# A change to a kernel

A Trainium2 kernel in raw Bass. Each change is traced through the code before it is run; then its result is given, and at the end why.

## The inputs

From the reference program:

~~~python
D_MODEL = 1024
BATCH = 1
SEQ = 512
DEPTH = 1
DEC_BATCH = 1
DEC_SEQ = 64
PAST_LEN = 256
CHUNK = 64
Q_BLOCK = 128
N_MEM = 256
FOX_HEADS = 8
FOX_HEAD_DIM = 64
FOX_WIDTH = FOX_HEADS * FOX_HEAD_DIM
MLA_HEADS = 8
MLA_NOPE_DIM = 64
MLA_ROPE_DIM = 32
MLA_V_DIM = 64
MLA_WIDTH = MLA_HEADS * MLA_V_DIM
MLA_Q_RANK = 384
MLA_KV_RANK = 256
MIX_WIDTH = FOX_WIDTH + MLA_WIDTH
MEM_HEADS = 4
MEM_HEAD_DIM = 128
MEM_WIDTH = MEM_HEADS * MEM_HEAD_DIM
D_FF = -(-8 * D_MODEL // (3 * 256)) * 256
ROPE_THETA = 10000.0
RMS_EPS = 1e-6
FORGET_BIAS_INIT = 3.0
FOX_SCALE = FOX_HEAD_DIM ** -0.5
MLA_SCALE = (MLA_NOPE_DIM + MLA_ROPE_DIM) ** -0.5
MEM_SCALE = MEM_HEAD_DIM ** -0.5
IN_SPLITS = (FOX_WIDTH, FOX_WIDTH, FOX_WIDTH, FOX_HEADS, MLA_Q_RANK, MLA_KV_RANK, MLA_ROPE_DIM)
IN_WIDTH = 3 * FOX_WIDTH + FOX_HEADS + MLA_Q_RANK + MLA_KV_RANK + MLA_ROPE_DIM
kernel_name = "hybrid_fox_mla_streaming_step"
~~~

The reference program's inputs, by name, type and shape:

~~~text
x_prompt: float32 [1, 512, 1024]
x_sample: float32 [1, 64, 1024]
mem_prompt: float32 [1, 256, 1024]
cache_fox_k: float32 [1, 1, 256, 8, 64]
cache_fox_v: float32 [1, 1, 256, 8, 64]
cache_fox_logf: float32 [1, 1, 256, 8]
cache_mla_ckv: float32 [1, 1, 256, 256]
cache_mla_kr: float32 [1, 1, 256, 32]
cache_mem_k: float32 [1, 1, 256, 4, 128]
cache_mem_v: float32 [1, 1, 256, 4, 128]
g_mix: float32 [1, 1024]
w_in: float32 [1, 1024, 2216]
b_f: float32 [1, 8]
g_cq: float32 [1, 384]
w_uq: float32 [1, 384, 768]
g_ckv: float32 [1, 256]
w_ukv: float32 [1, 256, 1024]
g_fox_out: float32 [1, 512]
g_mla_out: float32 [1, 512]
w_o: float32 [1, 1024, 1024]
g_mem_src: float32 [1, 1024]
w_mk: float32 [1, 1024, 512]
w_mv: float32 [1, 1024, 512]
g_mem: float32 [1, 1024]
w_mq: float32 [1, 1024, 512]
w_mo: float32 [1, 512, 1024]
g_ffn: float32 [1, 1024]
w_gate: float32 [1, 1024, 2816]
w_up: float32 [1, 1024, 2816]
w_down: float32 [1, 2816, 1024]
g_final: float32 [1024]
~~~

## The kernel

This version passes the check below. Parts that the changes do not touch are left out, as marked.

~~~python
from contextlib import ExitStack
import numpy as np
import concourse.bass as bass
from concourse import mybir
F32 = mybir.dt.float32
F32R = mybir.dt.float32r
BF16 = mybir.dt.bfloat16
ALU = mybir.AluOpType
ACT = mybir.ActivationFunctionType
AX = mybir.AxisListType.X
D = 1024
TP, TS = 512, 64
T = TP + TS
HT = T // 2
PAST = 256
NK = TP + PAST + TS
# ... lines 17 to 19 left out
NM, MH, MD = 256, 4, 128
FF = 2816
KT = D // 128
FT = FF // 128
TT = 5
# ... lines 25 to 34 left out
B_WOF, B_MK, B_WOM, B_MV, B_MQ = (25, 26, 28, 30), (27, 29, 31, 33), (32, 34, 36, 38), (35, 37, 39, 41), (40, 42, 43, 44)
B_MO = 45
B_FRONT = 49
# ... lines 38 to 43 stand in the diff
UQ_AT = (25, 34, 38, 48, 50, 56, 64, 70)
KP_AT = (30, 40, 54, 60)
V_AT = ((27, 32, 33, 42, 43, 44, 45), (52, 53, 58, 62, 63, 66, 67))
# ... lines 47 to 57 left out
G_MIX, G_CQ, G_CKV, G_OUT, G_MEM, G_FFN, G_FIN, G_SRC, G_BF = 0, 8, 11, 13, 21, 29, 37, 45, 53
# ... lines 59 to 62 left out
S_LSD, S_LRC = S_SUM, S_SUM + 10
def tok(tt):
    return 128 if tt < 4 else TS
def build(nc, i_, o_, cum_dram):
# ... lines 67 to 75 left out
    ident, c = place("ident", [128, 128], F32, c)
    identb, c = place("identb", [128, 128], BF16, c)
    maskb, c = place("maskb", [128, 2, 128], BF16, c)
    gains, c = place("gains", [128, 64], F32, c)
    small, c = place("small", [128, 96], F32, c)
    ones, c = place("ones", [128, 8], F32, c)
    rstd, c = place("rstd", [128, T], F32, c)
    sqbase = c
    sqacc, c = place("sqacc", [128, TT * 128], F32, c)
    tmpbase = c
    tmp2, c = place("tmp2", [128, 2, T], F32, c)
    hbase = c
    hhi, c = place("hhi", [128, KT, T], F32R, c)
    lobase = c
    hlo, c = place("hlo", [128, KT, T], F32R, c)
# ... lines 91 to 97 left out
    evt, _ = place("evt", [128, T], F32, fbase)
    tabk, _ = place("tabk", [128, T], F32, c)
    rb, c = place("rb", [128, TT, 2, 64], F32, c)
    krf, c2 = place("krf", [128, NK], F32, c)
    osum, _ = place("osum", [64, T], F32, c)
    lfk, _ = place("lfk", [8, NK], F32, c)
# ... lines 104 to 106 left out
    xs, _ = place("xs", [128, KT, T], F32, xbase)
    vst, _ = place("vst", [128, 7, 512], F32, xbase)
# ... lines 109 to 114 left out
    xb, _ = place("xb", [128, KT, T], F32, xbase)
    mpt, c2 = place("mpt", [128, 1152], F32, xbase)
    mprobs, c2 = place("mprobs", [128, 5, 256], F32, c2)
    olof, _ = place("olof", [128, 8, T], F32, lobase)
    ncum, _ = place("ncum", [8, NK], F32, xbase + 14336)
    q1, q2, qf, k1, k2 = [], [], [], [], []
    c = rbase
    for p in range(4):
        t, c2 = place(f"q1{p}", [128, T], F32R, c)
        q1.append(t)
        t, _ = place(f"q2{p}", [128, T], F32R, c2)
# ... lines 126 to 134 left out
    fo, _ = place("fo", [128, 4, T], F32, vbase)
    va, _ = place("va", [128, 2, 7, 4, 64], F32, vbase + 14336)
# ... lines 137 to 141 left out
    ckvlo, _ = place("ckvlo", [128, 2, NK], F32R, c)
# ... lines 143 to 145 left out
    mstage, _ = place("mstage", [128, 2, 128], F32, rbase)
    bias, _ = place("bias", [8, 3, NK], F32R, rbase + 2 * rsize)
    qt, _ = place("qt", [128, T], F32, sqbase)
    kt, _ = place("kt", [128, NK], F32, tmpbase)
    xa, _ = place("xa", [128, KT, T], F32, cbase)
# ... lines 151 to 153 left out
    meml, _ = place("meml", [128, KT, NM], F32R, vbase)
    memf, _ = place("memf", [128, KT, NM], F32, vbase)
    msq, _ = place("msq", [128, KT, NM], F32, rbase + rsize)
    kmh, c2 = place("kmh", [128, MH, 512], F32R, rbase + rsize)
    kml, _ = place("kml", [128, MH, 512], F32R, c2)
# ... lines 159 to 163 left out
    mql, _ = place("mql", [128, MH, T], F32R, c2)
    mqf, c2 = place("mqf", [128, MH, T], F32, c2)
    assert c2 <= cbase
    molo, _ = place("molo", [128, MH, T], F32R, rbase)
# ... lines 168 to 170 left out
    hidlo, _ = place("hidlo", [128, FT, T], F32R, rbase)
# ... lines 172 to 176 left out
    for t in range(3):
        for k in range(4):
            a, _ = place(f"hidhi{4 * t + k}", [128, T], F32R, c + k * T * 4)
# ... lines 180 to 186 left out
    pp, c = place("pp", [128, 3, HT], F32, c)
    with ExitStack() as ctx:
        ps = ctx.enter_context(nc.psum_tensor("ps", [128, 8, 512], F32))
        flat = ps[:, :, :].rearrange("p a b -> p (a b)")
        def sem(name):
            return ctx.enter_context(nc.semaphore(name))
# ... lines 193 to 198 left out
        def f(ap):
            return ap.bitcast(F32)
# ... lines 201 to 208 left out
        z_load, z_hi, z_lo = sem("z_load"), sem("z_hi"), sem("z_lo")
# ... lines 210 to 212 left out
        s_x = [sem(f"x_tile{j}") for j in range(KT)]
        s_gain, s_c1, s_cv, s_clf = sem("s_gain"), sem("s_c1"), sem("s_cv"), sem("s_clf")
        s_init, s_mask, s_zero = sem("s_init"), sem("s_mask"), sem("s_zero")
        s_hhi, s_hlo, s_sq, s_acc = sem("s_hhi"), sem("s_hlo"), sem("s_sq"), sem("s_acc")
        s_gdone, s_cqhi, s_cqlo, s_cqsq, s_cqacc = (sem("s_gdone"), sem("s_cqhi"), sem("s_cqlo"), sem("s_cqsq"),
                                                    sem("s_cqacc"))
        n_col, n_sd, n_rc, n_row, n_rs, s_rc2 = (sem("n_col"), sem("n_sd"), sem("n_rc"), sem("n_row"), sem("n_rs"),
                                                 sem("s_rc2"))
        r_x, r_sq, r_acc, r_hi, r_lo = sem("r_x"), sem("r_sq"), sem("r_acc"), sem("r_hi"), sem("r_lo")
# ... lines 222 to 229 left out
        x_qhi, x_khi, x_qlo, x_klo = sem("x_qhi"), sem("x_khi"), sem("x_qlo"), sem("x_klo")
        x_qdup, x_kdup = sem("x_qdup"), sem("x_kdup")
        s_kst = [sem(f"s_kst{p}") for p in range(4)]
# ... lines 233 to 239 stand in the diff
        s_osq, s_oacc, s_ohi, s_olo = sem("s_osq"), sem("s_oacc"), sem("s_ohi"), sem("s_olo")
        s_frc, s_xa1 = sem("s_frc"), sem("s_xa1")
# ... lines 242 to 245 left out
        s_wmt = sem("s_wmt")
        s_mqev, s_mqhi, s_mqlo = sem("s_mqev"), sem("s_mqhi"), sem("s_mqlo")
# ... lines 248 to 254 stand in the diff
        s_y, s_yst, d_half = sem("s_y"), sem("s_yst"), sem("d_half")
        past = slice(T, NK)
        fox_k = i_["fox_k"].rearrange("p (k n) -> p k n", k=4)
        C1 = [(ident[:, :], i_["consts"][:, C_ID:C_ID + 128]),
              (mstage[:, :, :], i_["consts"][:, C_MASK:C_END].rearrange("p (a b) -> p a b", a=2)),
              (tabk[64:128, :], i_["consts"][64:128, C_TABK:C_TABK + T]),
              (tabq[:, :], i_["consts"][:, C_TABQ:C_TABQ + T]),
              (krf[64:128, past], i_["mla_kr"]),
              (ckvf[:, :, past], i_["mla_ckv"].rearrange("p (k n) -> p k n", k=2))]
        N_C1 = len(C1)
        block = ctx.enter_context(nc.Block())
        PAIR_QK = (3, 0, 1, 2, 3, 0, 1, 2)
        PAIR_WOM = (3, 0, 1, 3, 0, 1, 3, 0)
        PAIR_MQ = (3, 0, 2, 2)
        PAIR_MO = (2, 1, 0, 3, 2, 1, 0, 3)
        P_AT = (0, 128, 384, 768, 1280)
        def front(b, lo, k, n):
            return (wlo if lo else whi)[:, b % 3, 0:k * n].rearrange("p (k n) -> p k n", k=k)
        def ffw(b, lo, k, n):
            t = (wlo3 if lo else whi3)[:, 0:k * n] if b % 4 == 0 else (wlo if lo else whi)[:, b % 4 % 3, 0:k * n]
            return t.rearrange("p (k n) -> p k n", k=k)
        def w_operand(lo, j):
            if j < 2:
                return (wlo3 if lo else whi3)[:, 512 * j:512 * j + 512]
            return (wlo if lo else whi)[:, (1, 1, 2, 2, 0)[j - 2], 512 * (j % 2):512 * (j % 2) + 512]
# ... lines 280 to 282 left out
        x_high = slice(HT, T)
# ... lines 284 to 362 left out
        def _(pe):
# ... lines 364 to 368 left out
            def wide(pair, kn, w, x, first=True, last=True, k0=0, wait_k=None):
                for k in range(kn):
                    if wait_k is not None:
                        wait_k(k)
                    for half in range(2):
                        c = slice(half * HT, half * HT + HT)
                        mm = product(ps[:, 2 * pair + half, 0:HT], w(k), [t[:, k0 + k, c] for t in x],
                                     first and k == 0, last and k == kn - 1)
                return mm
            def columns(bank, source, tiles=TT, at=0):
                for tt in range(tiles):
                    mm = nc.tensor.matmul(ps[:, bank, at + tt:at + tt + 1], source[:, 128 * tt:128 * tt + 128], ones[:, 0:1],
                                          start=True, stop=True)
                return mm
            def spread(out, col, tiles):
                for tt in tiles:
                    n, at = tok(tt), 128 * (tt - tiles[0])
# ... lines 386 to 406 stand in the diff
                wide(pair, KT, lambda k: [front(b, lo, KT, 128)[:, k, :] for lo in (0, 1)], x1).then_inc(f_used[b % 3], 1)
            full(B_CQ2, 3)
            pe.wait_ge(s_acc, 7)
            pe.wait_ge(s_init, 1)
            pe.wait_ge(s_cqlo, 1)
            pe.wait_ge(s_cqsq, 1)
            columns(0, sqacc).then_inc(n_col, 1)
# ... lines 414 to 418 left out
            spread(rows2(0), small[:, S_RCM:S_RCM + 5], range(TT)).then_inc(n_row, 1)
# ... lines 420 to 422 left out
            pe.wait_ge(n_rs, 1)
# ... lines 424 to 427 left out
            for c in range(4):
# ... lines 429 to 437 left out
                if c == 0:
# ... lines 439 to 441 left out
                    columns(5, sqacc, at=5).then_inc(s_ccol, 1)
# ... lines 443 to 752 left out
            def memout(m, k0=0, k1=4):
                b, pair = B_MO + m // 2, PAIR_MO[m]
# ... lines 755 to 772 left out
                if k1 == 4:
                    mm.then_inc(f_used[b % 3] if m % 2 else s_gdone, 1)
# ... lines 775 to 795 left out
            memout(1, 3, 4)
            for m in range(2, 8):
                memout(m)
# ... lines 799 to 806 stand in the diff
                    if c == 1 and k == 4:
                        pe.wait_ge(n_rc, 5)
                        for tt in range(TT):
                            bank, at = (4 + tt, HT) if tt < 4 else (7, HT + 128)
                            mm = spread(ps[:, bank, at:512], small[:, S_RCC:S_RCC + 5], range(tt, tt + 1))
                        mm.then_inc(n_row, 1)
                    for half in range(2):
                        cc = slice(half * HT, half * HT + HT)
                        mm = product(ps[:, 2 * c + half, 0:HT], [ffw(c, lo, KT, 128)[:, k, :] for lo in (0, 1)],
                                     [t[:, k, cc] for t in x1], k == 0, k == KT - 1)
                mm.then_inc(g_used, 1)
                if c == 0:
                    pe.wait_ge(r_acc, 7 + 7)
                    pe.wait_ge(r_x, 8 + 8)
                    columns(7, sqacc, at=HT + 192).then_inc(n_col, 1)
            def seven(p):
                for j in range(7):
                    low_done(pe, j, p)
                    if p == (0, None):
                        if j in W_T:
                            pe.wait_ge(r_lo, W_T[j])
                        if j in (0, 2, 4):
                            pe.wait_ge((s_gr, s_hf, s_gr, s_hf)[j // 2], j // 4 + 1)
# ... lines 830 to 847 left out
            def down_part(n, k0, k1):
# ... lines 849 to 851 left out
                for k in range(k0, k1):
                    t = sum(DOWN_K[:c]) + k
                    if m == 0:
                        pe.wait_ge(s_hidlo, t + 1)
# ... lines 856 to 871 left out
            def last_columns(half):
                pe.wait_ge(r_acc, 14 + 8 + half)
                for n in range(3):
                    at = half * HT + 96 * n
                    mm = nc.tensor.matmul(ps[0:96, 4 + half, n:n + 1], sqacc[:, at:at + 96], ones[:, 0:1], start=True, stop=True)
                mm.then_inc(n_col, 1)
            def last_rows(half):
                pe.wait_ge(n_rc, 6 + half)
                for n in range(3):
                    at = S_LRC + 3 * half + n
                    mm = nc.tensor.transpose(ps[:, half, 96 * n:96 * n + 96], small[0:96, at:at + 1].to_broadcast([96, 128]),
                                             ident[0:96, 0:96])
                mm.then_inc(n_row, 1)
            pe.wait_ge(r_x, 16 + KT - 2)
            for half in range(2):
                cc = slice(half * HT, half * HT + HT)
                for c in range(3):
# ... lines 889 to 891 left out
                    for k in range(kn):
                        t = sum(DOWN_K[:c]) + k
                        mm = product(ps[:, 6 + half, 0:HT], [ffw(n, lo, kn, 128)[:, k, :] for lo in (0, 1)],
                                     [h_tile(t)[:, cc], hidlo[:, t, cc]], t == 0, t == FT - 1)
                        if half == 1 and t == 6:
                            last_columns(0)
                        elif half == 1 and t == 13:
                            last_rows(0)
                    if half == 1:
# ... lines 901 to 907 stand in the diff
            copy = ACT.Copy
            def activation(out, src, func=copy, **kw):
                return nc.scalar.activation(out, src, func, **kw)
            def split(b):
# ... lines 912 to 917 left out
            def deviation(out, src, n):
                return activation(out, src, ACT.Sqrt, bias=eps, scale=1.0 / n)
            act.wait_ge(z_load, 16)
# ... lines 921 to 928 stand in the diff
                if j in (1, 5):
                    split(1 + j // 4)
                if j == 1:
                    activation(sqacc[:, 0:T], xs[:, 0, :], ACT.Square).then_inc(s_sq, 1)
                elif j > 1:
                    need(act, s_acc, j - 3)
                    activation(tmp2[:, (j - 1) % 2, :], xs[:, j - 1, :], ACT.Square).then_inc(s_sq, 1)
            act.wait_ge(s_acc, 5)
            activation(tmp2[:, 1, :], xs[:, 7, :], ACT.Square).then_inc(s_sq, 1)
            split(3)
            split(4)
            act.wait_ge(s_gdone, 2)
            activation(halves(cqhi[:, 0, :]), two(0), scale=gains[:, G_CQ:G_CQ + 1]).then_inc(s_cqhi, 1)
            activation(halves(sq2[:, 0:T]), two(0), ACT.Square).then_inc(s_cqsq, 1)
            used(act, 3)
            activation(halves(cqhi[:, 1, :]), two(1), scale=gains[:, G_CQ + 1:G_CQ + 2]).then_inc(s_cqhi, 1)
            act.wait_ge(s_acc, 7)
            activation(halves(tmp2[:, 0, :]), two(1), ACT.Square).then_inc(s_cqsq, 1)
            split(5)
            act.wait_ge(n_col, 1)
            deviation(small[:, S_RCM:S_RCM + 5], ps[:, 0, 0:5], D).then_inc(n_sd, 1)
            used(act, B_CQ2)
            activation(halves(cqhi[:, 2, :]), two(3), scale=gains[:, G_CQ + 2:G_CQ + 3]).then_inc(s_cqhi, 1)
            activation(halves(tmp2[:, 1, :]), two(3), ACT.Square).then_inc(s_cqsq, 1)
            split(6)
            for j in range(2):
                used(act, B_CKV + j)
                activation(halves(ckvf[:, j, 0:T]), two((1, 3)[j])).then_inc(s_kvev, 1)
                if j == 0:
                    activation(halves(sqacc[:, 0:T]), two(1), ACT.Square).then_inc(s_kvsq, 1)
                    split(7)
                else:
                    act.wait_ge(s_cqacc, 1)
                    activation(halves(tmp2[:, 0, :]), two(3), ACT.Square).then_inc(s_kvsq, 1)
# ... lines 963 to 968 left out
            act.wait_ge(s_init, 2)
# ... lines 970 to 1264 left out
            def hid_high(t):
                act.wait_ge(g_used, G_END - 7 + (3 if t < 4 else 4 if t < 8 else 5 if t < 12 else 6 if t < 20 else 7))
                activation(h_tile(t), hidf[:, t, :]).then_inc(s_hidhi, 1)
# ... lines 1268 to 1293 left out
            for m in range(KT):
# ... lines 1295 to 1300 left out
                if m < KT - 1:
                    act.wait_ge(r_x, 16 + m + 1)
                    need(act, r_acc, 14 + m)
                    activation(tmp2[:, 0, :], xb[:, m, :], ACT.Square).then_inc(r_sq, 1)
            for half in range(2):
                cc = slice(half * HT, half * HT + HT)
                act.wait_ge(r_x, 16 + KT + half)
                act.wait_ge(r_acc, 14 + KT - 1)
                activation(tmp2[:, 0, cc], xb[:, KT - 1, cc], ACT.Square).then_inc(r_sq, 1)
# ... lines 1310 to 1315 stand in the diff
            def gain(g, j):
                return gains[:, g + j:g + j + 1]
            v.memset(ones[:, :], 1.0)
            v.memset(small[:, 1:96], 1.0)
            v.memset(sqacc[:, T:TT * 128], 1.0)
            v.memset(sq2[:, T:TT * 128], 1.0)
            v.memset(probs[0:TS, P_AT[4] + 320:P_AT[4] + 384], 0.0)
            v.memset(small[:, S_EPS:S_EPS + 1], EPS).then_inc(s_init, 1)
            def add_square(j):
                dve.wait_ge(s_sq, j + 1)
                need(dve, s_acc, j - 1)
                v.tensor_tensor(sqacc[:, 0:T], sqacc[:, 0:T], tmp2[:, j % 2, :], ALU.add).then_inc(s_acc, 1)
# ... lines 1328 to 1336 stand in the diff
            add_square(6)
            add_square(7)
            dve.wait_ge(s_hlo, KT)
            v.memset(vst[64:128, 6, :], 0.0).then_inc(s_init, 1)
            def cq_low(j, pair):
                dve.wait_ge(s_cqhi, j + 1)
                dve.wait_ge(s_cqsq, j + 1)
                v.scalar_tensor_tensor(halves(cqlo[:, j, :]), two(pair), gain(G_CQ, j), halves(f(cqhi[:, j, :])),
                                       ALU.mult, ALU.subtract).then_inc(s_cqlo, 1)
            def cq_add(j):
                dve.wait_ge(s_cqsq, j + 1)
                need(dve, s_cqacc, j - 1)
                v.tensor_tensor(sq2[:, 0:T], sq2[:, 0:T], tmp2[:, j - 1, :], ALU.add).then_inc(s_cqacc, 1)
# ... lines 1350 to 1356 left out
            v.tensor_tensor(small[:, S_RC2:S_RC2 + 5], rcm, rcm, ALU.mult).then_inc(s_rc2, 1)
            dve.wait_ge(s_c1, 16 * N_C1)
            v.tensor_copy(maskb[:, :, :], mstage[:, :, :])
            v.tensor_copy(identb[:, :], ident[:, :]).then_inc(s_mask, 1)
            cq_low(2, 3)
            cq_add(2)
            dve.wait_ge(n_row, 1)
            v.tensor_copy(rstd[:, :], rows2(0)).then_inc(n_rs, 1)
            dve.wait_ge(n_rs, 1)
            ta, tb = vst[64:96, 0:2, 0:HT], vst[64:96, 2:4, 0:HT]
            za, zb = tabk[0:8, :], ncum[:, 0:T]
            v.tensor_tensor(halves(za), two(2)[0:8], halves(rstd[0:8, :]), ALU.mult).then_inc(s_f, 1)
            v.tensor_tensor(tabk[64:128, :], tabk[64:128, :], rstd[64:128, :], ALU.mult).then_inc(s_kr, 1)
            dve.wait_ge(s_f, 1)
            v.tensor_scalar(za, za, gains[0:8, G_BF:G_BF + 1], None, ALU.add).then_inc(s_kr, 1)
            dve.wait_ge(s_kr, 1)
            v.tensor_tensor(ta, two(2)[64:96], halves(tabk[64:96, :]), ALU.mult).then_inc(s_krt, 1)
            v.tensor_tensor(tb, two(2)[96:128], halves(tabk[96:128, :]), ALU.mult).then_inc(s_krt, 1)
            dve.wait_ge(s_kr, 2)
            v.scalar_tensor_tensor(zb, za, -1.0, za, ALU.mult, ALU.min).then_inc(s_f, 1)
# ... lines 1377 to 1382 left out
            v.tensor_tensor(sqacc[:, 0:T], sqacc[:, 0:T], tmp2[:, 0, :], ALU.add).then_inc(s_kvacc, 1)
# ... lines 1384 to 1393 left out
            v.tensor_tensor(small[:, S_F10:S_F10 + 10].rearrange("p (a b) -> p a b", a=2), t10.rearrange("p (a b) -> p a b", a=2),
                            rcm.unsqueeze(1).to_broadcast([128, 2, 5]), ALU.mult).then_inc(s_lat, 1)
            dve.wait_ge(s_fe, 2)
            dve.wait_ge(s_f, 3)
            v.tensor_tensor(lfk[:, 0:T], za, zb, ALU.subtract).then_inc(s_lf, 1)
# ... lines 1399 to 1406 left out
            v.tensor_tensor_scan(ncum[:, TP:T], one.to_broadcast([8, TS]), lfk[:, TP:T], ncum[:, NK - 1:NK],
                                 ALU.mult, ALU.subtract).then_inc(s_ncum, 1)
# ... lines 1409 to 1445 left out
            for i in range(3):
                p, pair = i // 2, PAIR_QK[i]
# ... lines 1448 to 1638 left out
            def query_lo(h):
                dve.wait_ge(s_mqhi, h + 1)
                v.tensor_tensor(mql[:, h, :], mqf[:, h, :], f(mqh[:, h, :]), ALU.subtract).then_inc(s_mqlo, 1)
# ... lines 1642 to 1644 left out
            for s in range(5 * MH + 6):
# ... lines 1646 to 1662 left out
                if 1 <= s < 5 * MH + 1:
# ... lines 1664 to 1670 left out
                    v.tensor_scalar(mprobs[0:n, u, :], mprobs[0:n, u, :], small[0:n, to:to + 1], None, ALU.mult).then_inc(m_sc, 1)
                if s in (10, 15, 20, 25):
                    h = s // 5 - 2
                    dve.wait_ge(m_ohi, h + 1)
                    v.tensor_tensor(molo[:, h, :], rows2(6), f(mohi[:, h, :]), ALU.subtract).then_inc(m_olo, 1)
            def low3(m):
                dve.wait_ge(r_hi, 8 + m + 1)
                v.scalar_tensor_tensor(hlo[:, m, :], xb[:, m, :], gain(G_FFN, m), f(hhi[:, m, :]),
                                       ALU.mult, ALU.subtract).then_inc(r_lo, 1)
            for m in range(8):
                if m % 2:
                    used(dve, B_MO + m // 2)
                else:
                    dve.wait_ge(s_gdone, 7 + m // 2)
                v.tensor_tensor(halves(xb[:, m, :]), two(PAIR_MO[m]), halves(xa[:, m, :]), ALU.add).then_inc(r_x, 1)
# ... lines 1686 to 1691 left out
            def t_sum(n, a, b):
# ... lines 1693 to 1695 left out
                v.tensor_tensor(tf[:, n - 1, :, :], a, b, ALU.subtract).then_inc(t_f, 1)
            def t_rest(n):
                dve.wait_ge(r_hi, 16 + n + 1)
                v.tensor_tensor(t_lo[n], tf[:, T_OF[n] - 1, :, :], f(t_hi[n]), ALU.subtract).then_inc(r_lo, 1)
            gt, ut = tmp2[:, 0, :], tmp2[:, 1, :]
            def early_gate(t):
                dve.wait_ge(g_used, 2 * t + 1)
                v.tensor_tensor(halves(gt), two(2 * t), halves(rstd[:, :]), ALU.mult).then_inc(s_gr, 1)
            def early_hidden(t):
                dve.wait_ge(g_used, 2 * t + 2)
                dve.wait_ge(s_silu, t + 1)
                v.tensor_tensor(halves(hidf[:, t, :]), two(2 * t + 1), halves(gt), ALU.mult).then_inc(s_hf, 1)
                dve.wait_ge(s_hf, t + 1)
            def weight_sums(p):
                raw = w_raw(p)
                a11, a12, a21, a22 = raw[:, 0, 0:512], raw[:, 0, 512:1024], raw[:, 1, 0:512], raw[:, 1, 512:1024]
                if p[1] is None:
                    dve.wait_ge(w_load[p[0] % 2], 32 * (p[0] // 2 + 1))
                else:
# ... lines 1715 to 1717 left out
                    reach(dve, w_copy, -2, 3, p)
                    a21 = p_a21
                v.tensor_tensor(first_sum(p), a21, a22, ALU.add).then_inc(w_vec, 1)
                sums_done(dve, 0, p)
                v.tensor_tensor(ss[:, 1, :], first_sum(p), a11, ALU.subtract).then_inc(w_vec, 1)
                sums_done(dve, 1, p)
                v.tensor_tensor(ss[:, 2, :], a12, ss[:, 1, :], ALU.subtract).then_inc(w_vec, 1)
                v.tensor_tensor(ss[:, 3, :], a11, a21, ALU.subtract).then_inc(w_vec, 1)
            def op_rest(j, p):
                reach(dve, g_hi, 4 + j + 1, 7, p)
                src = first_sum(p) if j == 4 else ss[:, W_SUM[j], :]
                v.tensor_tensor(w_operand(1, j), src, f(w_operand(0, j)), ALU.subtract).then_inc(w_vec, 1)
            first = (0, None)
            dve.wait_ge(n_sd, 5)
            v.reciprocal(small[:, S_RCC:S_RCC + 5], small[:, S_COL:S_COL + 5]).then_inc(n_rc, 1)
            weight_sums(first)
            dve.wait_ge(n_row, 5)
            v.tensor_copy(rstd[:, 0:TP].rearrange("p (a b) -> p a b", a=4), ps[:, 4:8, HT:HT + 128])
            v.tensor_copy(rstd[:, TP:T], ps[:, 7, HT + 128:HT + 192]).then_inc(n_rs, 1)
            dve.wait_ge(n_rs, 5)
            early_gate(0)
            early_hidden(0)
            t_sum(1, hf[:, 0:4, x_high], hf[:, 0:4, x_low])
            t_sum(2, hf[:, 4:8, x_high], tf[:, 0, :, :])
            t_sum(3, hf[:, 4:8, x_high], hf[:, 0:4, x_high])
# ... lines 1743 to 1753 left out
            v.memset(sqacc[:, 0:T], 0.0).then_inc(s_init, 1)
# ... lines 1755 to 1759 left out
            def gate_low(p, q):
# ... lines 1761 to 1763 left out
                v.tensor_tensor(gt[:, x_low], ps[:, 1, 0:HT], pp[:, 0, :], ALU.add).then_inc(w_vec, 1)
            def second(p, q):
                reach(dve, g_used, 4 + 3, 7, q)
                v.tensor_tensor(pp[:, 1, :], ps[:, 2, 0:HT], pp[:, 0, :], ALU.add).then_inc(w_vec, 1)
            def third(p, q):
                reach(dve, g_used, 4 + 4, 7, q)
                own(p, V_U2)
                v.tensor_tensor(pp[:, 2, :], ps[:, 3, 0:HT], pp[:, 1, :], ALU.add).then_inc(w_vec, 1)
            def up_high(p, q):
                reach(dve, g_used, 4 + 5, 7, q)
                own(p, V_U3)
                v.tensor_tensor(ut[:, x_high], ps[:, 4, 0:HT], pp[:, 2, :], ALU.add).then_inc(w_vec, 1)
                v.tensor_tensor(gt[:, x_high], ps[:, 4, 0:HT], pp[:, 1, :], ALU.add).then_inc(w_vec, 1)
            def up_low(p, q):
                reach(dve, g_used, 4 + 6, 7, q)
                v.tensor_tensor(ut[:, x_low], ps[:, 5, 0:HT], pp[:, 2, :], ALU.add).then_inc(w_vec, 1)
            def hid_rest(t):
                dve.wait_ge(s_hidhi, t + 1)
                v.tensor_tensor(hidlo[:, t, :], hidf[:, t, :], f(h_tile(t)), ALU.subtract).then_inc(s_hidlo, 1)
            def hidden(p, q):
                reach(dve, g_used, 4 + 7, 7, q)
                own(p, V_U4)
                v.tensor_tensor(gt[:, x_high], ps[:, 1, 0:HT], gt[:, x_high], ALU.add).then_inc(w_vec, 1)
                own(p, V_G2)
                v.tensor_tensor(gt, gt, rstd[:, :], ALU.mult).then_inc(w_vec, 1)
# ... lines 1789 to 1795 left out
                v.tensor_tensor(hidf[:, t, :], gt, ut, ALU.mult).then_inc(w_vec, 1)
# ... lines 1797 to 1825 left out
            def residual(m, count, cols, src, scale):
                v.tensor_tensor(scale(ut[:, cols]), src, scale(rstd[:, cols]), ALU.mult).then_inc(s_dsc, 1)
                dve.wait_ge(s_dsc, count + 1)
                v.tensor_tensor(xb[:, m, cols], xb[:, m, cols], ut[:, cols], ALU.add).then_inc(r_x, 1)
            def squares(count, cols):
                dve.wait_ge(r_x, 16 + count + 1)
                dve.wait_ge(r_sq, 16 + count + 1)
                dve.wait_ge(s_init, 3)
                need(dve, r_acc, 14 + count)
                v.tensor_tensor(sqacc[:, cols], sqacc[:, cols], tmp2[:, 0, cols], ALU.add).then_inc(r_acc, 1)
            for m in range(KT - 1):
                dve.wait_ge(g_used, 4 + 7 * NW + (5 + m if m < 2 else 3 * m + 3))
                residual(m, m, slice(0, T), two(2 * (m % 2) + 1), halves)
                squares(m, slice(0, T))
            def reciprocals(half):
                dve.wait_ge(n_sd, 6 + half)
                v.reciprocal(small[0:96, S_LRC + 3 * half:S_LRC + 3 * half + 3], small[0:96, S_LSD + 3 * half:S_LSD + 3 * half + 3])\
                    .then_inc(n_rc, 1)
            def outputs(half, tiles):
                cc = slice(half * HT, half * HT + HT)
                dve.wait_ge(n_row, 6 + half)
                for j in tiles:
                    v.scalar_tensor_tensor(xb[:, j, cc], xb[:, j, cc], gain(G_FIN, j), ps[:, half, 0:HT], ALU.mult, ALU.mult)\
                        .then_inc(s_y, 1)
            dve.wait_ge(d_half, 1)
            residual(KT - 1, KT - 1, x_low, ps[:, 6, 0:HT], lambda a: a)
            squares(KT - 1, x_low)
            reciprocals(0)
# ... lines 1854 to 1864 stand in the diff
            def rest(b):
                n = BLOCK_COLS[b]
                pool.wait_ge(f_hi, b + 1)
                g.tensor_tensor(wlo[:, b % 3, 0:n], wraw[:, b % 2, 0:n], f(whi[:, b % 3, 0:n]), ALU.subtract).then_inc(f_lo, 1)
            pool.wait_ge(f_hi, 1)
            g.tensor_tensor(wlo[:, 0, 384:768], wraw[:, 0, 384:768], f(whi[:, 0, 384:768]), ALU.subtract).then_inc(f_lo, 1)
            for b in range(1, 11):
# ... lines 1872 to 1879 left out
                if b == 7:
                    pool.wait_ge(f_lo, b + 1)
                    pool.wait_ge(s_sq, KT)
                    pool.wait_ge(s_hlo, KT)
# ... lines 1884 to 1886 left out
            for j in range(2):
                pool.wait_ge(s_kvhi, j + 1)
                pool.wait_ge(s_kvst, 16)
                g.tensor_tensor(ckvlo[:, j, :], ckvf[:, j, :], f(ckvhi[:, j, :]), ALU.subtract).then_inc(s_kvlo, 1)
                rest(12 + j)
            def query_lo(c):
# ... lines 1893 to 1896 left out
                g.tensor_tensor(q1[c % 4][half_b(c), :], qt[a, :], f(q1[c % 4][a, :]), ALU.subtract).then_inc(x_qlo, 1)
                pool.wait_ge(x_qlo, c + 1)
            def key_lo(c):
# ... lines 1900 to 1903 left out
                g.tensor_tensor(k2[c % 4][a, :], kt[a, :], f(k1[c % 4][a, :]), ALU.subtract).then_inc(x_klo, 1)
# ... lines 1905 to 1918 left out
            for s in range(LAST + 1):
                if s in RB_BUILD:
                    p = RB_BUILD.index(s)
                    pool.wait_ge(s_ri, p + 1)
                    if p > 0:
                        pool.wait_ge(s_fdone, nth(RB_AT[p - 1] + 1) + 1)
                    g.tensor_copy(rb[:, :, :, :], small[:, S_RI[p % 2]:S_RI[p % 2] + 10].rearrange("p (u h) -> p u h", h=2)
                                  .unsqueeze(3).to_broadcast([128, TT, 2, 64])).then_inc(s_rb, 1)
# ... lines 1927 to 1936 left out
                if s in KR_AT:
# ... lines 1938 to 1943 left out
                    else:
                        pool.wait_ge(s_rb, {0: 2, 1: 3}[r])
                    g.tensor_copy(k1[r][64:128, :], krf[64:128, :]).then_inc(s_krc, 1)
                    pool.wait_ge(s_krc, 2 * r + 1)
                    g.tensor_tensor(k2[r][64:128, :], krf[64:128, :], f(k1[r][64:128, :]), ALU.subtract).then_inc(s_krc, 1)
                    pool.wait_ge(s_krc, 2 * r + 2)
                if s - 1 in HIGH_AT and s not in (HIGH_AT[0] + 1, HIGH_AT[4] + 1):
# ... lines 1951 to 1953 left out
                    g.tensor_tensor(sqacc[:, 0:T], sqacc[:, 0:T], tmp2[:, j % 2, :], ALU.add).then_inc(s_oacc, 1)
# ... lines 1955 to 1959 left out
            def memory_key_lo(m):
                pool.wait_ge(s_mkhi, m + 1)
                pool.wait_ge(s_mkst, 16)
                g.tensor_tensor(kml[:, m, :], kmf[:, m, :], f(kmh[:, m, :]), ALU.subtract).then_inc(s_mklo, 1)
# ... lines 1964 to 1979 left out
            def gained(m):
                pool.wait_ge(r_x, 8 + m + 1)
                g.tensor_scalar(hf[:, m, :], xb[:, m, :], gains[:, G_FFN + m:G_FFN + m + 1], None, ALU.mult).then_inc(x_hf, 1)
# ... lines 1983 to 1993 left out
            def op_low(j, p):
# ... lines 1995 to 1997 left out
                g.tensor_tensor(w_operand(1, j), src, f(w_operand(0, j)), ALU.subtract).then_inc(g_lo, 1)
# ... lines 1999 to 2005 left out
            step((NW - 1, None))
            for n in range(KT * len(DOWN_K)):
                w = DOWN_W[n]
# ... lines 2009 to 2014 stand in the diff
                need(sp, f_lo, b - 1)
                n = BLOCK_COLS[b]
                sp.dma_start(wraw[:, b % 2, 0:n], i_["w_front"][:, BLOCK_AT[b]:BLOCK_AT[b] + n]).then_inc(f_load[b % 2], 16)
            def x_tile(j, dst):
                sp.dma_start(dst[:, j, :], i_["x_t"][:, T * j:T * j + T]).then_inc(s_x[j], 16)
            def packed(name, k):
# ... lines 2021 to 2027 stand in the diff
            for j in range(2, 6):
                x_tile(j, xs)
            sp.wait_ge(z_lo, 1)
            load(2)
            x_tile(6, xs)
            x_tile(7, xs)
# ... lines 2034 to 2038 left out
            sp.wait_ge(s_init, 2)
# ... lines 2040 to 2044 left out
            sp.dma_start(lfk[:, T:NK], i_["fox_logf"]).then_inc(s_clf, 16)
# ... lines 2046 to 2136 left out
            for c in (2, 3):
                sp.wait_ge(g_lo, c - 1)
                ff_load(c, i_["w_ff"][:, WB * c:WB * c + WB])
            def pair_load(p):
                raw = w_raw(p)
                for c in range(2):
                    if p[1] is None:
                        src = i_["w_ff"][:, WB * (2 * p[0] + 4 + c):WB * (2 * p[0] + 5 + c)]
                    else:
                        src = i_["w_ff"][:, bass.ds(4 * WB * p[1] + WB * (2 * p[0] + 4 + c), WB)]
# ... lines 2147 to 2156 left out
            for n in range(KT * len(DOWN_K)):
                w = DOWN_W[n]
                if n in (0, 2):
                    sp.wait_ge(g_lo, 4 + 3 * (NW - 1 + n // 2))
                elif n >= 4:
                    sp.wait_ge(g_lo, 4 + 3 * NW + n - 3)
# ... lines 2163 to 2172 stand in the diff
                sp.wait_ge(s_kst[p], 16)
            sp.wait_ge(s_mkst, 16)
            sp.wait_ge(s_mvst, 16)
            sp.wait_ge(s_out, 32)
            sp.wait_ge(s_yst, 32 * KT)
def constants():
# ... lines 2179 to 2183 left out
    half = RD // 2
    inv = np.float32(10000.0) ** (-np.arange(half, dtype=np.float32) / np.float32(half))
    pos = np.concatenate([np.arange(TP), PAST + np.arange(TS)]).astype(np.float32)
    ang = pos[:, None] * inv[None, :]
    cos, sin = np.cos(ang).astype(np.float32), np.sin(ang).astype(np.float32)
    both = np.concatenate([cos, cos, -sin, sin], 1).T
# ... lines 2190 to 2227 left out
def down_blocks(down):
    cuts = [128 * sum(DOWN_K[:c]) for c in range(4)]
    order = [(m, c) for c in range(3) for m in range(2)] + [(m, c) for m in range(2, KT) for c in range(3)]
# ... lines 2231 to 2252 left out
    for at, gain in ((G_MIX, g_mix), (G_CQ, g_cq), (G_CKV, g_ckv), (G_OUT, g_fox_out), (G_OUT + 4, g_mla_out), (G_MEM, g_mem),
                     (G_FFN, g_ffn), (G_FIN, g_final), (G_SRC, g_mem_src)):
# ... lines 2255 to 2277 left out
def kernel(x_prompt, x_sample, mem_prompt, cache_fox_k, cache_fox_v, cache_fox_logf, cache_mla_ckv, cache_mla_kr,
# ... lines 2279 to 2286 left out
    i_ = {k: nc.dram_tensor(k, a.shape, F32, kind="ExternalInput").ap() for k, a in ins.items()}
# ... lines 2288 to 2292 left out
~~~

## The check

Each version is built for the chip and then run in the instruction-level simulator with its race detector on. The run must end, and the outputs must be finite and agree with the reference within bounds. A version can fail by a data race, a semaphore race, a deadlock, NaN or inf, wrong values, a read of memory that it has not written, or a refusal by the build. The simulator fills memory that was never written with NaN and refuses most reads of bytes that still belong to an earlier tile. The race detector takes semaphore waits and drains, with what follows from them, as order. Queue order serves between TensorE's matmuls and transposes, except in the row-tile case below; on another engine it does not order a compute instruction's write after an earlier compute instruction's read, whatever the distance. It also counts as data races, when nothing orders them, two engines on one PSUM bank and 32-partition quadrant, reads included; two matmuls from different row tiles of one tiling mode into one bank and quadrant; and two Pool instructions in which different Q7 cores both read or both write the same 16 partitions, the cores being counted from each operand's start partition. A wait on an engine's compute instruction covers its earlier compute instructions. Most reads of SBUF or PSUM bytes last written under another tensor's name are refused, padding included.

## Change 1, to the kernel above

~~~diff
--- before.py
+++ after.py
@@ -38,6 +38,8 @@
 BLOCK_COLS = [768 if b < 4 or b in B_UQ else 1024 for b in range(B_FRONT)]
 BLOCK_AT = [sum(BLOCK_COLS[:b]) for b in range(B_FRONT + 1)]
 DOWN_K = (8, 8, 6)
+Y_POOL = 3
+WARM = 14
 TICKS = 80
 LAST = 96
 QK_AT = (1, 3, 5, 7, 10, 12, 15, 17, 20, 22)
@@ -233,7 +235,7 @@
         s_out, s_bias = sem("s_out"), [sem("s_bias0"), sem("s_bias1")]
         s_qk, s_mx, s_ex, s_tr = sem("s_qk"), sem("s_mx"), sem("s_ex"), sem("s_tr")
         s_pta, s_ptv, s_pv0, s_pvp, s_pv = sem("s_pta"), sem("s_ptv"), sem("s_pv0"), sem("s_pvp"), sem("s_pv")
-        s_o, s_ri, s_rb, s_on = sem("s_o"), sem("s_ri"), sem("s_rb"), sem("s_on")
+        s_o, s_ri, s_rb, z_x = sem("s_o"), sem("s_ri"), sem("s_rb"), sem("z_x")
         s_fdone, s_fev = sem("s_fdone"), sem("s_fev")
         s_uqhi, s_uqlo, s_khi, s_krc = (sem("s_uqhi"), sem("s_uqlo"), sem("s_khi"),
                                                 sem("s_krc"))
@@ -248,7 +250,7 @@
         m_qk, m_mx, m_ex, m_tr = sem("m_qk"), sem("m_mx"), sem("m_ex"), sem("m_tr")
         m_pta, m_ptv, m_pv0, m_pv = sem("m_pta"), sem("m_ptv"), sem("m_pv0"), sem("m_pv")
         m_ri, m_sc, m_ohi, m_olo = sem("m_ri"), sem("m_sc"), sem("m_ohi"), sem("m_olo")
-        s_gr, s_hf, s_silu, s_hm, s_hidhi, s_hidlo = (sem("s_gr"), sem("s_hf"), sem("s_silu"), sem("s_hm"), sem("s_hidhi"),
+        s_gr, s_hf, s_silu, y_pool, s_hidhi, s_hidlo = (sem("s_gr"), sem("s_hf"), sem("s_silu"), sem("y_pool"), sem("s_hidhi"),
                                                      sem("s_hidlo"))
         w_load = [sem("w_load0"), sem("w_load1")]
         w_vec, w_copy, t_f, x_hf, s_dsc = sem("w_vec"), sem("w_copy"), sem("t_f"), sem("x_hf"), sem("s_dsc")
@@ -386,21 +388,28 @@
                     mm = nc.tensor.transpose(out[:, at:at + n], col[0:n, tt:tt + 1].to_broadcast([n, 128]), ident[0:n, 0:n])
                 return mm
             x1 = (hhi, hlo)
+            pe.wait_ge(s_init, 1)
+            for _ in range(WARM):
+                nc.tensor.matmul(ps[0:64, 7, 0:64], sqacc[:, T:T + 64], sqacc[:, T:T + 64], start=True, stop=True)
             for b in range(4):
                 for kk in range(2):
                     k = 2 * b + kk
                     if k == 0:
-                        pe.wait_ge(z_lo, 1)
+                        pe.wait_ge(z_lo, 2)
                     elif k == 1 or kk == 0:
                         pe.wait_ge(f_lo, b + 1)
-                    pe.wait_ge(s_hlo, k + 1)
-                    for m, pair in enumerate((2, 0, 1)):
-                        w = [front(b, lo, 2, 384)[:, kk, 128 * m:128 * m + 128] for lo in (0, 1)]
-                        for half in range(2):
+                    if k > 0:
+                        pe.wait_ge(s_hlo, k + 1)
+                    order = [(m, half) for half in range(2) for m in range(3)] if k == 0 else [(m, half) for m in range(3) for half in range(2)]
+                    for m, half in order:
+                            if k == 0 and m == 0 and half == 1:
+                                pe.wait_ge(s_hlo, 1)
+                            pair = (2, 0, 1)[m]
+                            w = [front(b, lo, 2, 384)[:, kk, 128 * m:128 * m + 128] for lo in (0, 1)]
                             c = slice(half * HT, half * HT + HT)
                             mm = product(ps[:, 2 * pair + half, 0:HT], w, [t[:, k, c] for t in x1], k == 0, k == 7)
-                        if k == 7 and m < 2:
-                            mm.then_inc(s_gdone, 1)
+                            if k == 7 and m < 2 and half == 1:
+                                mm.then_inc(s_gdone, 1)
                 mm.then_inc(f_used[b % 3], 1)
             def full(b, pair):
                 pe.wait_ge(f_lo, b + 1)
@@ -799,8 +808,6 @@
             for c in range(4):
                 pe.wait_ge(g_lo, c + 1)
                 pe.wait_ge(r_x, 8 + (7, 6, 5, 8)[c])
-                if c == 2:
-                    pe.wait_ge(n_rs, 5)
                 for k in range(KT):
                     if c == 0:
                         pe.wait_ge(r_lo, 8 + k + 1)
@@ -901,7 +908,14 @@
                         mm.then_inc(g_used, 1)
                 if half == 0:
                     mm.then_inc(d_half, 1)
-            last_columns(1)
+            pe.wait_ge(r_acc, 14 + 7)
+            for n in range(3):
+                nc.tensor.matmul(ps[0:96, 5, n:n + 1], sqacc[:, HT + 96 * n:HT + 96 * n + 96], ones[:, 0:1], start=True, stop=False)
+            pe.wait_ge(r_sq, 16 + KT + 1)
+            for n in range(3):
+                mm = nc.tensor.matmul(ps[0:96, 5, n:n + 1], tmp2[:, 0, HT + 96 * n:HT + 96 * n + 96], ones[:, 0:1],
+                                      start=False, stop=True)
+            mm.then_inc(n_col, 1)
             last_rows(1)
         @block.scalar
         def _(act):
@@ -921,8 +935,13 @@
             activation(whi[:, 0, 0:384], wraw[:, 0, 0:384]).then_inc(z_hi, 1)
             act.wait_ge(s_gain, 16)
             for j in range(KT):
+                c = slice(0, T)
+                if j == 0:
+                    act.wait_ge(z_x, 16)
+                    activation(hhi[:, 0, 0:HT], xs[:, 0, 0:HT], scale=gains[:, G_MIX:G_MIX + 1]).then_inc(z_hi, 1)
+                    c = slice(HT, T)
                 act.wait_ge(s_x[j], 16)
-                activation(hhi[:, j, :], xs[:, j, :], scale=gains[:, G_MIX + j:G_MIX + j + 1]).then_inc(s_hhi, 1)
+                activation(hhi[:, j, c], xs[:, j, c], scale=gains[:, G_MIX + j:G_MIX + j + 1]).then_inc(s_hhi, 1)
                 if j == 0:
                     act.wait_ge(f_load[0], 16)
                     activation(whi[:, 0, 384:768], wraw[:, 0, 384:768]).then_inc(f_hi, 1)
@@ -1310,6 +1329,8 @@
                 act.wait_ge(n_col, 6 + half)
                 activation(small[0:96, S_LSD + 3 * half:S_LSD + 3 * half + 3], ps[0:96, 4 + half, 0:3], ACT.Sqrt,
                            bias=small[0:96, S_EPS:S_EPS + 1], scale=1.0 / D).then_inc(n_sd, 1)
+            act.wait_ge(n_row, 7)
+            activation(pp[:, 0, :], ps[:, 1, 0:HT]).then_inc(n_rs, 1)
         @block.vector
         def _(dve):
             v = nc.vector
@@ -1328,9 +1349,13 @@
             dve.wait_ge(z_hi, 1)
             v.tensor_tensor(wlo[:, 0, 0:384], wraw[:, 0, 0:384], f(whi[:, 0, 0:384]), ALU.subtract).then_inc(z_lo, 1)
             dve.wait_ge(s_gain, 16)
+            dve.wait_ge(z_hi, 2)
+            v.scalar_tensor_tensor(hlo[:, 0, 0:HT], xs[:, 0, 0:HT], gain(G_MIX, 0), f(hhi[:, 0, 0:HT]), ALU.mult, ALU.subtract)\
+                .then_inc(z_lo, 1)
             for j in range(KT):
+                c = slice(0 if j else HT, T)
                 dve.wait_ge(s_hhi, j + 1)
-                v.scalar_tensor_tensor(hlo[:, j, :], xs[:, j, :], gain(G_MIX, j), f(hhi[:, j, :]), ALU.mult, ALU.subtract)\
+                v.scalar_tensor_tensor(hlo[:, j, c], xs[:, j, c], gain(G_MIX, j), f(hhi[:, j, c]), ALU.mult, ALU.subtract)\
                     .then_inc(s_hlo, 1)
                 if j >= 3:
                     add_square(j - 2)
@@ -1854,11 +1879,9 @@
             outputs(0, range(4))
             dve.wait_ge(g_used, 4 + 7 * NW + 3 * KT)
             residual(KT - 1, KT, x_high, ps[:, 7, 0:HT], lambda a: a)
-            outputs(0, range(4, 6))
-            squares(KT, x_high)
-            outputs(0, range(6, 8))
+            outputs(0, range(4, 8))
             reciprocals(1)
-            outputs(1, range(8))
+            outputs(1, range(Y_POOL, 8))
         @block.gpsimd
         def _(pool):
             g = nc.gpsimd
@@ -2009,6 +2032,13 @@
                 pool.wait_ge(g_hi, 4 + 7 * NW + n + 1)
                 g.tensor_tensor(ffw(n, 1, 1, w)[:, 0, :], (wraw2, wraw)[n % 4 // 2][:, n % 2, 0:w], f(ffw(n, 0, 1, w)[:, 0, :]),
                                 ALU.subtract).then_inc(g_lo, 1)
+            for j in range(Y_POOL):
+                pool.wait_ge(r_sq, 16 + j + 1)
+                g.tensor_scalar(xb[:, j, x_high], xb[:, j, x_high], gains[:, G_FIN + j:G_FIN + j + 1], None, ALU.mult).then_inc(y_pool, 1)
+            pool.wait_ge(n_rs, 6)
+            pool.wait_ge(y_pool, Y_POOL)
+            for j in range(Y_POOL):
+                g.tensor_tensor(xb[:, j, x_high], xb[:, j, x_high], pp[:, 0, :], ALU.mult).then_inc(y_pool, 1)
         @block.sync
         def _(sp):
             def load(b):
@@ -2021,7 +2051,8 @@
                 return i_[name].rearrange("p (k n) -> p k n", k=k)
             sp.dma_start(gains[:, :], i_["consts"][:, C_GAIN:C_GAIN + 64]).then_inc(s_gain, 16)
             sp.dma_start(wraw[:, 0, 0:384], i_["w_front"][:, 0:384]).then_inc(z_load, 16)
-            x_tile(0, xs)
+            sp.dma_start(xs[:, 0, 0:HT], i_["x_t"][:, 0:HT]).then_inc(z_x, 16)
+            sp.dma_start(xs[:, 0, HT:T], i_["x_t"][:, HT:T]).then_inc(s_x[0], 16)
             sp.dma_start(wraw[:, 0, 384:768], i_["w_front"][:, 384:768]).then_inc(f_load[0], 16)
             x_tile(1, xs)
             load(1)
@@ -2163,10 +2194,17 @@
                 sp.dma_start((wraw2, wraw)[n % 4 // 2][:, n % 2, 0:w], i_["w_down"][:, cut:cut + w])\
                     .then_inc((w_load[0], g_load[0], w_load[1], g_load[1])[n % 4], 16)
                 cut += w
-            for n in range(2 * KT):
-                j, at = n % KT, n // KT * HT
-                sp.wait_ge(s_y, n + 1)
+            def y_store(j, at):
                 sp.dma_start(o_["y"][:, T * j + at:T * j + at + HT], xb[:, j, at:at + HT]).then_inc(s_yst, 16)
+            for j in range(KT):
+                sp.wait_ge(s_y, j + 1)
+                y_store(j, 0)
+            for j in (3, 4, 0, 5, 6, 1, 7, 2):
+                if j < Y_POOL:
+                    sp.wait_ge(y_pool, Y_POOL + j + 1)
+                else:
+                    sp.wait_ge(s_y, KT + j - Y_POOL + 1)
+                y_store(j, HT)
             sp.wait_ge(s_kvst, 16)
             sp.wait_ge(s_vst, 32)
             for p in range(4):
~~~

### Trace

1. The hunks, in order.
- Constants `Y_POOL = 3`, `WARM = 14`.
- Semaphore `s_on` becomes `z_x`; `s_hm` becomes `y_pool`.
- PE front: 14 warm-up matmuls from `sqacc[:, 576:640]` into `ps[0:64, 7, 0:64]`; for k = 0 the order goes by halves, with waits `z_lo` 2 and a later `s_hlo` 1.
- PE gate/up loop: `pe.wait_ge(n_rs, 5)` at c == 2 is removed (banks 4, 5).
- PE tail: `last_columns(1)` becomes six matmuls into `ps[0:96, 5, 0:3]`, from `sqacc` and `tmp2[:, 0]`.
- ACT: `hhi[:, 0]` split in halves (`z_x`, `z_hi`); a final copy of bank 1 to `pp[:, 0, :]`, incrementing `n_rs`.
- DVE: `hlo[:, 0]` split in halves (`z_lo`); `squares(KT, x_high)` removed; `outputs(1, range(3, 8))`.
- Pool: scales `xb[:, 0:3, x_high]` by gains and by `pp[:, 0, :]` (`y_pool`).
- SP: `xs[:, 0]` loaded in halves; y stores reordered.

2. Warm-up. Are its operands written? `v.memset(sqacc[:, T:TT * 128], 1.0)` writes columns 576..639 under `sqacc`, and the later `memset(...).then_inc(s_init, 1)` on the same engine covers it. PE waits `s_init` 1. The output is 64 partitions by 64 fp32 columns, K = 128, the same row tile as the later matmuls. The front loop uses pairs 2, 0, 1 (banks 4, 5, 0, 1, 2, 3). Bank 7 is next written by `full(B_CQ2, 3)` with a start on k = 0, in TensorE queue order. ACT's `activation(sqacc[:, 0:T], ...)` touches columns 0..575 only. Closed.

3. `z_hi` and `z_lo`. ACT increments `z_hi` to 1 (weights) and 2 (`hhi[:, 0, 0:288]`, after `z_x` 16 and `s_gain` 16). DVE waits `z_hi` 2, which also orders its read of `xs[:, 0, 0:288]` after the DMA, then increments `z_lo` to 2. PE waits `z_lo` 2 for half 0 and `s_hlo` 1 before (m = 0, half = 1). `sp.wait_ge(z_lo, 1)` still refers to the first increment of one engine. The square of `xs[:, 0, :]` at j == 1 follows both `z_x` and `s_x[0]` waits. `s_gdone` is incremented at k = 7 for (0,1) and (1,1): still 2. No gap here.

4. The removed wait. At c == 1, k == 4, `spread` writes `ps[:, 4 + tt, 288:...]` for banks 4 to 7 and increments `n_row` to 5. DVE then does `dve.wait_ge(n_row, 5)`, `v.tensor_copy(rstd[:, 0:TP]..., ps[:, 4:8, HT:HT + 128])` and a second copy with `.then_inc(n_rs, 1)`, the fifth increment. At c == 2 PE writes `ps[:, 4, 0:288]` and `ps[:, 5, 0:288]` on all 128 partitions; at c == 3 banks 6 and 7. The columns differ from those read, but the check counts two engines on one bank and quadrant as a race. The Trainium skill, in "PSUM — Partial Sum Buffer", states that a different address in the same bank and quadrant still collides. What orders the c == 2 matmuls after the copy now?

5. Remaining waits at c == 2: `pe.wait_ge(g_lo, 3)` and `pe.wait_ge(r_x, 8 + 5)`.
- `r_x` 13 comes from the DVE loop `for m in range(8)` at m = 4, which stands before `dve.wait_ge(n_sd, 5)` and so before the copy. It gives no order. At c == 3, `r_x` 16 is m = 7, also earlier than the copy.
- `r_lo` waits apply to c == 0 only, `n_rc` 5 to c == 1; the reciprocal precedes the copy.
- `g_lo` 3 is Pool's low part of weight block 2. Its load waits `sp.wait_ge(g_lo, c - 1)` = 1, that is block 0's low part, which PE needed already at c == 0. By `ffw`, block 2 sits in slot 2, freed by front blocks. Nothing printed ties it to `n_rs`.
The Pool and ACT lines that produce `g_hi` and `g_lo` 3 are left out.
On the printed lines `n_rs` 5 was the only link from the copy to PE at c == 2. After `n_row` 5, PE runs k = 4..7 of c == 1 and enters banks 4 and 5 with no wait on DVE's copy. DVE meanwhile has `weight_sums(first)`, with its `w_load` wait, ahead of the copy. The copy and the matmuls are unordered: a bank conflict for the detector on any schedule.

6. Tail matmuls into bank 5. The loop issues n = 0, 1, 2 with `start=True, stop=False` into columns 0, 1, 2 of partitions 0..95. The same skill page states that a first matmul clears the written-bits of the whole bank on the quadrants it writes, and that a matmul without that flag overwrites where the bit is clear. After n = 0: bit of column 0 set. After n = 1: cleared, column 1 set. After n = 2: only column 2 set. The second loop, `start=False`, then overwrites columns 0 and 1 with the sum of tile 7's squares alone, and adds only in column 2. Tokens 288..479 get a deviation from one eighth of the squares, so `y` there is finite and roughly 2.8 times too large. This fault is certain, but lies at the end of the run.

7. Waits of those matmuls. `r_acc` 21 is `squares(6, ...)`, which completes the high half of `sqacc` for tiles 0..6; `squares(7, x_low)` writes columns 0..287 only. For `r_sq`: `squares(count)` waits `16 + count + 1`, so m = 0..6 give 17..23, half 0 gives 24 and half 1 gives 25 = `16 + KT + 1`. The count agrees. With `squares(KT, x_high)` go only its own waits; `r_acc` 23 is no longer awaited, as `last_columns(1)` is gone.

8. Bank 1 at the end. `last_rows(1)` writes `ps[:, 1, 0:288]` and raises `n_row` to 7. ACT waits `n_row` 7 and reads `ps[:, 1, 0:HT]`. DVE's `outputs(1, ...)` waits `n_row` 7 and reads `ps[:, 1, 0:HT]` five times. Neither waits on the other: DVE has no wait on `n_rs` 6. Two engines read one bank and quadrant, which the check counts as a race. This is a second conflict, wholly on printed lines.

9. Pool tail. Operands `xb`, `gains`, `pp` are SBUF, all from partition 0. `pool.wait_ge(r_sq, 17 + j)` orders the scaling after ACT's square of `xb[:, j, :]`, itself after `r_x`. `y_pool` 3 separates the two passes; `n_rs` 6 is ACT's increment, after DVE's fifth through the `n_row` chain. Stores wait `y_pool` 4, 5, 6 for j = 0, 1, 2 and `s_y` 9..13 for j = 3..7; DVE gives 8 + 5 = 13. Sixteen stores give 256 = `32 * KT`. No wait is left unmet.

10. Weighing. Three faults stand. First met is the unordered pair of step 5, DVE's copy from banks 4 to 7 against the c == 2 matmuls, subject to the unseen `g_lo` lines. Should those lines close it, the ACT and DVE reads of bank 1 in step 8 are still unordered during the run, before outputs are compared. The wrong sums of step 6 would show only at the comparison. The forecast is a data race on a PSUM bank.

Verdict before the run: it fails with a data race (chance of passing: 2 in 100).

### Result

The version failed with a data race.

~~~text
PsumBankConflict: PSUM bank conflict (core 0): PE WRITE(ps) and the earlier DVE READ(ps) both use PSUM bank 4, partitions 0-31, and nothing orders them: the earlier instruction is DVE instruction #495 and engine PE is only synchronized with DVE instructions through #490.
Prior Instruction I-8024 : DVE TensorCopy wait:S[n_row]>=5 out=[dt.float32@rstd_58_set:[[576, 128], [1, 512]]] in=[dt.float32@ps_set+2336:[[4096, 128], [512, 4], [1, 128]]] 
Current Instruction I-3812 :  PE Matmult wait:S[r_x]>=13 out=[dt.float32@ps_set+2048:[[4096, 128], [1, 288]]] in=[dt.float32r@hhi_61_set:[[4608, 128], [1, 288]], dt.float32r@whi_50_set+2048:[[3072, 128], [1, 128]]] start_tensor_calc=True stop_tensor_calc=False tile_size=(128, 128) tile_position=(0, 0) 
~~~

## Trying a fix

Steps 4 and 5 found this: PE's c == 2 write to bank 4, waiting only `r_x` 13, meets DVE #495, the copy after `n_row` 5; PE knows DVE through #490. `n_rs` 5 must return. Steps 6 and 8 name two more faults, mended here as well.

~~~diff
--- before.py
+++ after.py
@@ -809,4 +809,6 @@
                 pe.wait_ge(g_lo, c + 1)
                 pe.wait_ge(r_x, 8 + (7, 6, 5, 8)[c])
+                if c == 2:
+                    pe.wait_ge(n_rs, 5)
                 for k in range(KT):
                     if c == 0:
@@ -911,5 +913,5 @@
             pe.wait_ge(r_acc, 14 + 7)
             for n in range(3):
-                nc.tensor.matmul(ps[0:96, 5, n:n + 1], sqacc[:, HT + 96 * n:HT + 96 * n + 96], ones[:, 0:1], start=True, stop=False)
+                nc.tensor.matmul(ps[0:96, 5, n:n + 1], sqacc[:, HT + 96 * n:HT + 96 * n + 96], ones[:, 0:1], start=n == 0, stop=False)
             pe.wait_ge(r_sq, 16 + KT + 1)
             for n in range(3):
@@ -1882,4 +1884,5 @@
             outputs(0, range(4, 8))
             reciprocals(1)
+            dve.wait_ge(n_rs, 6)
             outputs(1, range(Y_POOL, 8))
         @block.gpsimd
~~~

`n_rs` 5 orders both copies before PE enters banks 4 to 7. `n_rs` 6 puts ACT's bank 1 read before DVE's; ACT needs only `n_row` 7, which follows `reciprocals(1)`, so no cycle forms. One start clears bank 5's bits; columns 1 and 2 overwrite, then all three add. The remaining risk is a conflict on left-out lines late in the run, or a simulator objection to the open accumulation in bank 5. Chance of passing: 85 in 100.

The patched version stopped with an error in the simulator.

~~~text
RuntimeError: I-5494: start=False matmul into ps outside an open accumulation group in that PSUM bank (none started, already stopped, or the data belongs to another group): missing start=True?
~~~

### A second try, on top of the first

The conflict on bank 4 is gone; the patch for step 6 fell short. The message names no line, but its start=False matmul outside an open group is likely the tail's. There `start=n == 0` opened the group, and the second loop's n = 0 matmul on `ps[0:96, 5, 0:1]` carried stop=True; its n = 1 matmul then came with start=False after that stop, likely outside any open group. Written-bits alone would have carried the sums; the simulator also asks for an open group over the data. A start on each column in the old order would bring back step 6: each start clears the bits of the columns before it. With a start on each column, each column must finish before the next starts: `sqacc` with start, `tmp2` with stop, then n + 1. The wait for `r_sq` 25 goes inside n == 0, so one `sqacc` matmul still goes ahead of it.

~~~diff
--- before.py
+++ after.py
@@ -913,7 +913,7 @@
             pe.wait_ge(r_acc, 14 + 7)
             for n in range(3):
-                nc.tensor.matmul(ps[0:96, 5, n:n + 1], sqacc[:, HT + 96 * n:HT + 96 * n + 96], ones[:, 0:1], start=n == 0, stop=False)
-            pe.wait_ge(r_sq, 16 + KT + 1)
-            for n in range(3):
+                nc.tensor.matmul(ps[0:96, 5, n:n + 1], sqacc[:, HT + 96 * n:HT + 96 * n + 96], ones[:, 0:1], start=True, stop=False)
+                if n == 0:
+                    pe.wait_ge(r_sq, 16 + KT + 1)
                 mm = nc.tensor.matmul(ps[0:96, 5, n:n + 1], tmp2[:, 0, HT + 96 * n:HT + 96 * n + 96], ones[:, 0:1],
                                       start=False, stop=True)
~~~

Every start=False matmul in the tail now follows a start on its own column, with no other start between them. A later start clears bits, not the data of a stopped column, just as in `last_columns`. The last matmul still raises `n_col`, and ACT raises `r_sq` 25 without needing `n_col` 7, so the wait closes no cycle. A fault after this point, in the ACT, Pool or store tail, could still have been hidden. Chance of passing: 88 in 100.

The patched version passed the check.

The run confirms the three repairs only together, and the patched version was not run on a chip. No run tested `dve.wait_ge(n_rs, 6)` alone, so step 8's conflict stays a reading of the code. The patch cures the faults by order and by closing each column's group. It gives up the removal of the `n_rs` 5 wait, two of the three `sqacc` matmuls ahead of `r_sq` 25, and the overlap of ACT's bank 1 read with DVE's.

## Why change 1 failed

The rule that decides the case, from the check and from the Trainium skill, "PSUM — Partial Sum Buffer", is that two engines on one bank and quadrant need order, whatever the columns. Before the change `if c == 2: pe.wait_ge(n_rs, 5)` supplied it: `n_rs` reaches 5 on the second copy, which covers the first. That page reports a collision error and wrong reads, so a chip would be harmed when the two overlap (not run).

The runs showed a second rule: for matmuls issued as in this tail, the simulator refuses a `start=False` one when no accumulation group is open in that bank, as after a stop. By the skill page the written-bits alone would let one start serve three columns. With a start per column, each column has to be finished before the next start clears its bit, and a finished column keeps its data.

The trace in hindsight. The forecast was right. Steps 4 and 5 decided it: they named the DVE copy out of banks 4 to 7, the c == 2 matmul into bank 4 and the insufficient `r_x` 13, as the message does. Step 5 rested on left-out lines for `g_lo` 3; the message settles that they give no order up to the copy. Step 8 rests on printed lines alone; its conflict on bank 1 and the overwritten sums of step 6 were never run unmended, since the failing version stopped earlier. The refusal in the first try concerned the order of the tail's groups as mended there, not those sums. Its wording suggests that the simulator would also refuse the unmended tail. So the claim of step 10 that step 6 "would show only at the comparison" is not borne out, and the finite `y` of step 6 holds at most for a chip. The factor "roughly 2.8" in step 6 is an estimate for tiles of equal size.

To carry over. When a TensorE wait is removed, list the PSUM banks and quadrants that the following matmuls write and find, for every other engine's read or write there, a wait that remains, direct or through other engines, and puts one of the two before the other. Disjoint columns in one bank and quadrant do not make the pair safe. Where several sums share a bank and quadrant and each has its own start, finish each accumulation group before the next one starts.
